# A change to a kernel

A Trainium2 kernel in raw Bass. Each change is traced through the code before it is run; then its result is given, and at the end why.

## The inputs

From the reference program:

~~~python
D_MODEL = 1024
BATCH = 1
SEQ = 512
DEPTH = 2
DEC_BATCH = 8
DEC_SEQ = 1
PAST_LEN = 4096
PAGE_SIZE = 128
N_EVEN = (DEPTH + 1) // 2
N_ODD = DEPTH // 2
GLA_HEADS = 4
GLA_DK = D_MODEL // 16
GLA_DV = D_MODEL // 8
GLA_K_WIDTH = GLA_HEADS * GLA_DK
GLA_V_WIDTH = GLA_HEADS * GLA_DV
GATE_RANK = 16
GATE_NORMALIZER = 16.0
POOL_WINDOWS = (2, 4, 8, 16)
POOL_GROUPS = len(POOL_WINDOWS)
POOL_WIDTH = D_MODEL // 2
POOL_GROUP_WIDTH = POOL_WIDTH // POOL_GROUPS
POOL_BUF = max(POOL_WINDOWS) - 1
EVEN_IN = 2 * GLA_K_WIDTH + 2 * GLA_V_WIDTH + GATE_RANK + POOL_WIDTH
RET_HEADS = 4
RET_DK = D_MODEL // RET_HEADS
RET_DV = 2 * RET_DK
RET_QK_WIDTH = RET_HEADS * RET_DK
RET_V_WIDTH = RET_HEADS * RET_DV
ODD_IN = 2 * RET_QK_WIDTH + 2 * RET_V_WIDTH
ROPE_BASE = 10000.0
D_FF = -(-8 * D_MODEL // (3 * 256)) * 256
CHUNK = 64
EPS = 1e-6
kernel_name = "hybrid_gla_pool_retnet_step"
_drawn_inputs = setup_inputs
def setup_inputs(seed: int = 0) -> dict:
    key = jax.random.key(seed)
    ks = jax.random.split(key, 24)
    f32 = jnp.float32
    def nrm(k, shape, scale):
        return jax.random.normal(k, shape, f32) * scale
    return {
        "x_prompt": nrm(ks[0], (BATCH, SEQ, D_MODEL), 1.0),
        "x_sample": nrm(ks[1], (DEC_BATCH, DEC_SEQ, D_MODEL), 1.0),
        "state_gla": nrm(ks[2], (N_EVEN, DEC_BATCH, GLA_HEADS, GLA_DK, GLA_DV), 0.5),
        "state_pool": nrm(ks[3], (N_EVEN, DEC_BATCH, POOL_BUF, POOL_WIDTH), 1.0),
        "state_ret": nrm(ks[4], (N_ODD, DEC_BATCH, RET_HEADS, RET_DK, RET_DV), 1.0),
        "norm_mix": 1.0 + nrm(ks[5], (DEPTH, D_MODEL), 0.02),
        "norm_ffn": 1.0 + nrm(ks[6], (DEPTH, D_MODEL), 0.02),
        "norm_final": 1.0 + nrm(ks[7], (D_MODEL,), 0.02),
        "w_in_even": nrm(ks[8], (N_EVEN, D_MODEL, EVEN_IN), D_MODEL ** -0.5),
        "w_gate_b": nrm(ks[9], (N_EVEN, GATE_RANK, GLA_K_WIDTH), GATE_RANK ** -0.5),
        "b_gate": nrm(ks[10], (N_EVEN, GLA_K_WIDTH), 0.1),
        "gla_gain": 1.0 + nrm(ks[11], (N_EVEN, GLA_DV), 0.02),
        "pool_w": nrm(ks[12], (N_EVEN, POOL_GROUPS, POOL_GROUP_WIDTH, POOL_GROUP_WIDTH),
                       POOL_GROUP_WIDTH ** -0.5),
        "pool_scale": 1.0 + nrm(ks[13], (N_EVEN, POOL_WIDTH), 0.02),
        "w_out_even": nrm(ks[14], (N_EVEN, GLA_V_WIDTH + POOL_WIDTH, D_MODEL),
                          (GLA_V_WIDTH + POOL_WIDTH) ** -0.5),
        "w_in_odd": nrm(ks[15], (N_ODD, D_MODEL, ODD_IN), D_MODEL ** -0.5),
        "w_out_odd": nrm(ks[16], (N_ODD, RET_V_WIDTH, D_MODEL), RET_V_WIDTH ** -0.5),
        "w_ffn_gate": nrm(ks[17], (DEPTH, D_MODEL, D_FF), D_MODEL ** -0.5),
        "w_ffn_up": nrm(ks[18], (DEPTH, D_MODEL, D_FF), D_MODEL ** -0.5),
        "w_ffn_down": nrm(ks[19], (DEPTH, D_FF, D_MODEL), D_FF ** -0.5),
    }
def setup_inputs(seed=0):
    import zlib
    import numpy as np
    out = dict(_drawn_inputs(seed))
    spreads = {}
    factors = {'norm_ffn': 2.875, 'norm_final': 2.864, 'gla_gain': 5.311, 'pool_scale': 3.709}
    for name, (base, spread) in spreads.items():
        noise = np.random.default_rng([zlib.crc32(name.encode()), seed]).standard_normal(out[name].shape)
        drawn = base * np.exp(spread * noise) if base else spread * noise
        out[name] = __import__('jax').numpy.asarray(drawn.astype(out[name].dtype))
    for name, factor in factors.items():
        out[name] = (out[name] * factor).astype(out[name].dtype)
    return out
~~~

## The kernel

This version passes the check below. Parts that the changes do not touch are left out, as marked.

~~~python
from contextlib import ExitStack
import numpy as np
import concourse.bass as bass
from concourse import mybir
F32 = mybir.dt.float32
F32R = mybir.dt.float32r
ACT = mybir.ActivationFunctionType
ALU = mybir.AluOpType
ds = bass.ds
P = 128
DM, KT = 1024, 8
NP_, NS, T = 512, 8, 520
HT = T // 2
BLK = NP_ // P
FT = 22
CH = 64
NCH = NP_ // CH
W_FULL, W_DOWN = 2048, 11 * P
HEADS = 4
EPS = 1e-6
N_E, N_EO, N_F, N_D, N_OI, N_OO = 8, 4, FT, 16, 24, 8
# ... lines 22 to 25 left out
C_OI = C_D[0] + N_D
C_OO = C_OI + N_OI
# ... lines 28 to 33 left out
M_EO = len(E_ORDER)
M_F = [M_EO + 8, 0]
M_D = [M_F[0] + 2 * FT, 0]
M_OI = M_D[0] + 8
# ... lines 38 to 43 stand in the diff
    at = nc.alloc_sbuf_tensor_at
    cursor = [16544]
    def fixed(name, shape, dt):
        t = at(name, shape, dt, offset=cursor[0])
        cursor[0] += (int(np.prod(shape[1:])) * 4 + 31) // 32 * 32
        return t
    TB = T * 4
    raw = [fixed(f"raw{i}", [P, W_FULL], F32) for i in range(2)]
    whi = [fixed(f"whi{i}", [P, W_FULL], F32R) for i in range(2)]
    wlo = [fixed(f"wlo{i}", [P, W_FULL], F32R) for i in range(2)]
    x = fixed("x", [P, KT, T], F32)
    h = [fixed("h_hi", [P, KT, T], F32R), fixed("h_lo", [P, KT, T], F32R)]
# ... lines 56 to 63 stand in the diff
    rr = fixed("rr", [P, 20], F32)
    R, TOP = cursor[0], 229344
    def region(name, shape, dt, off):
        size = int(np.prod(shape[1:])) * 4
        assert R + off + size <= TOP, (name, R + off + size - TOP)
        return at(name, shape, dt, offset=R + off), off + size
# ... lines 70 to 75 left out
    states, _ = region("states", [P, 2, NCH, P], F32, o)
    ex, o = region("ex", [P, 2, T], F32, o3)
    kdtok, _ = region("kdtok", [P, BLK, 256], F32, o3)
# ... lines 79 to 81 left out
    gsil, _ = region("gsil", [P, 4, T], F32, o)
# ... lines 83 to 85 left out
    evs, _ = region("evs", [NS, 512], F32, o)
# ... lines 87 to 99 left out
    pout, o = region("pout", [P, 4, NS + 1, 15], F32, o)
    o32, oh = region("o32", [P, 16, T], F32, 0)
    o_lo, _ = region("o_lo", [P, 16, T], F32R, 0)
    o_hi, _ = region("o_hi", [P, 16, T], F32R, oh)
# ... lines 104 to 109 stand in the diff
    ktok, o = region("ktok", [P, BLK, 256], F32, o)
    rg, o = region("rg", [P, 4, T], F32, o)
# ... lines 112 to 119 stand in the diff
        ps = [ctx.enter_context(nc.psum_tensor(f"ps{i}", [P, 2, 512], F32)) for i in range(2)]
        ax = [ctx.enter_context(nc.psum_tensor(f"ax{i}", [P, 512], F32)) for i in range(4)]
        s_raw = [sem("raw0_loaded"), sem("raw1_loaded")]
        s_whi, s_wlo = sem("weights_hi"), sem("weights_lo")
        s_mm, s_out, s_half = sem("mtile_done"), sem("mtile_taken"), sem("half_mtile_done")
        s_x = [sem(f"x{i}_loaded") for i in range(4)]
        s_vec, s_ones, s_id, s_wa = sem("vec_loaded"), sem("ones_loaded"), sem("ident_loaded"), sem("wa_loaded")
        s_reset, s_wgb, s_gsl, s_poolw, s_pbuf, s_invc = [sem(n + "_loaded") for n in
                                                         ("reset", "wgb", "gs", "poolw", "pbuf", "invc")]
        s_eps = sem("eps_set")
        s_hhi, s_hlo = sem("h_hi_written"), sem("h_lo_written")
        s_sq, s_acc = sem("x_squared"), sem("squares_summed")
        s_ms, s_rt, s_rr, s_bc, s_rstd = (sem("mean_square"), sem("rms"), sem("rms_inverted"),
                                          sem("rstd_spread"), sem("rstd_written"))
        s_sg, s_hid, s_hidhi, s_hidlo = sem("silu_gate"), sem("hidden"), sem("hidden_hi"), sem("hidden_lo")
        s_wah, s_wal, s_z1, s_sp, s_la, s_b, s_eb, s_enb = [sem(n) for n in (
            "wa_hi_written", "wa_lo_written", "z_written", "softplus_step", "log_decay", "decay_summed",
            "decay_exp", "decay_exp_inv")]
        s_qe, s_ke, s_dl, s_edl, s_kd, s_gsd = [sem(n) for n in (
            "q_decayed", "k_decayed", "decay_to_end", "decay_to_end_exp", "k_decayed_to_end", "gla_dec_decayed")]
        s_vt, s_vtc, s_at, s_atc, s_am = [sem(n) for n in (
            "gla_v_turned", "gla_v_taken", "gla_att", "gla_att_taken", "gla_att_masked")]
        s_kt, s_ktc, s_vb, s_dn, s_u, s_st = [sem(n) for n in (
            "gla_kv_turned", "gla_kv_taken", "gla_v_spread", "gla_dec_state", "gla_chunk_kv", "gla_states")]
        s_o, s_oc, s_od, s_odc, s_osq = [sem(n) for n in (
            "gla_o", "gla_o_taken", "gla_dec_o", "gla_dec_o_taken", "gla_o_squared")]
        s_oms, s_ort, s_orr, s_obc, s_on = [sem(n) for n in (
            "gla_ms", "gla_rms", "gla_rms_inverted", "gla_rstd_spread", "gla_o_normed")]
        s_gs, s_og, s_ophi, s_oplo = sem("gla_silu"), sem("gla_gated"), sem("op_hi_written"), sem("op_lo_written")
        s_pl, s_pm, s_rows = sem("pool_step"), sem("pooled"), sem("pool_rows_written")
        s_es = sem("even_stores")
        r_cs, r_csr, r_d = sem("ret_tables_loaded"), sem("ret_tables_scaled"), sem("ret_decay_loaded")
        r_rp, r_rot, r_ks = sem("ret_rope_products"), sem("ret_rotated"), sem("ret_dec_k")
        r_tr, r_trc, r_sc, r_p = sem("ret_turned"), sem("ret_turned_taken"), sem("ret_scores"), sem("ret_probs")
        r_pv, r_pvc, r_st, r_stc, r_sto = [sem(n) for n in (
            "ret_pv", "ret_pv_taken", "ret_state", "ret_state_taken", "ret_state_stored")]
        r_in = [sem(f"ret_dec_in{i}") for i in range(4)]
# ... lines 157 to 168 stand in the diff
        def flat(t, i):
            return t[:, ds(i, 1), :].rearrange("p a n -> p (a n)")
        def two(t):
            return t[:].rearrange("p (b n) -> p b n", b=2)
        def mt(m):
            return ps[m % 2][:, :, 0:HT]
        def want(eng, s, v):
            if not isinstance(v, int) or v > 0:
                eng.wait_ge(s, v)
# ... lines 178 to 181 left out
        def _(sp):
            def load(c, slot, src, idx, n):
                if not isinstance(c, int) or c >= 2:
                    sp.wait_ge(s_whi, c - 1)
                    sp.wait_ge(s_wlo, c - 1)
                sp.dma_start(raw[slot][:, 0:n],
                             src[ds(idx, 1)].rearrange("a p n -> p (a n)")).then_inc(s_raw[slot], 16)
# ... lines 189 to 223 left out
        def _(act):
# ... lines 225 to 274 left out
            def pool_hi(q):
                act.wait_ge(s_mm, E_AT[f"p{q}"] + 1)
                act.activation(halves(op_hi, 4 + q), mt(E_AT[f"p{q}"]), ACT.Copy,
                               scale=vec[:, V_PS + q:V_PS + q + 1]).then_inc(s_ophi, 1)
# ... lines 279 to 307 left out
            act.activation(rt[:], ax[3][:, 64:84], ACT.Sqrt, bias=eps[:, 0:1], scale=8.0).then_inc(s_ort, 1)
            for q in range(HEADS):
                act.wait_ge(s_og, q + 1)
                act.activation(op_hi[:, q, :], tmp[q][:], ACT.Copy).then_inc(s_ophi, 1)
# ... lines 312 to 315 left out
            def ffn(l):
                c0, m0, d0, dm = C_F[l], M_F[l], C_D[l], M_D[l]
                nrm = 1 + 2 * l
                def pair(i, size, first=False):
                    for j in range(2):
# ... lines 321 to 324 left out
                        act.wait_ge(s_out, m0 + 2 * n + 1)
                        want(act, s_hid, g)
                        act.activation(t1[:], t0[:], ACT.Silu).then_inc(s_sg, 1)
# ... lines 328 to 330 left out
                        act.activation(flat(hid_hi, n), t3[:], ACT.Copy).then_inc(s_hidhi, 1)
# ... lines 332 to 335 left out
                def down(m, size):
                    if size:
                        hi(d0 + 2 * m + 2, 0, size, (s_half, KT * l + m + 1))
                    if l == 0:
                        h_hi(2, m, (s_out, dm + m + 1))
                    if size:
                        hi(d0 + 2 * m + 3, 1, size, (s_mm, dm + m + 1))
                with act.Fori(0, KT - 1) as m:
# ... lines 344 to 363 stand in the diff
                def chunk(n):
                    hi(C_OI + 6 * hh + n + 2, n % 2, W_FULL, (s_mm, m0 + 2 * n + 2))
# ... lines 366 to 394 stand in the diff
                    settled()
                    for b in range(2):
# ... lines 397 to 404 stand in the diff
                    act.activation(o32[:, ds(4 * hh + q, 1), 0:NP_].rearrange("p a n -> p (a n)"), ax[q % 2][:],
                                   ACT.Copy).then_inc(r_pvc, 1)
                def state(q):
                    act.wait_ge(r_st, 2 * hh + q + 1)
                    act.activation(rst[:, q, :], ax[q][:], ACT.Copy).then_inc(r_stc, 1)
# ... lines 410 to 431 stand in the diff
                    h_hi(3, n, (s_out, M_OO + n + 1))
                    hi(C_OO + n + 2, j, W_FULL, (s_mm, M_OO + n + 1))
            ffn(1)
            root(4)
        @block.vector
        def _(dve):
            def lo(c, slot, size):
                dve.wait_ge(s_whi, c + 1)
                dve.tensor_tensor(wlo[slot][:, 0:size], raw[slot][:, 0:size], whi[slot][:, 0:size].bitcast(F32),
                                  ALU.subtract).then_inc(s_wlo, 1)
            def h_lo(n, m):
                dve.wait_ge(s_hhi, 8 * n + m + 1)
                dve.scalar_tensor_tensor(out=flat(h[1], m), in0=flat(x, m), scalar=gain(n, m),
                                         in1=flat(h[0], m).bitcast(F32), op0=ALU.mult,
                                         op1=ALU.subtract).then_inc(s_hlo, 1)
# ... lines 447 to 449 left out
            def taken(m, par, out, other=None, op=ALU.mult):
                dve.wait_ge(s_mm, m + 1)
                dve.tensor_tensor(out, ps[par][:, :, 0:HT], two(rstd) if other is None else other, op).then_inc(s_out, 1)
            dve.wait_ge(s_wah, 1)
            dve.tensor_tensor(wa_lo[:], wa_raw[:], wa_hi[:].bitcast(F32), ALU.subtract).then_inc(s_wal, 1)
# ... lines 455 to 617 left out
            def ffn(l):
                c0, m0, d0, dm = C_F[l], M_F[l], C_D[l], M_D[l]
                def pair(i, size, first=False):
                    for j in range(2):
                        n = 2 * i + j
                        g = FT * l + n
                        if first and j == 0:
# ... lines 625 to 628 left out
                            else:
                                for q in range(4):
                                    dve.wait_ge(r_so[q], 16 * HEADS * NS // 4)
# ... lines 632 to 634 left out
                        dve.wait_ge(s_out, m0 + 2 * n + 2)
                        dve.wait_ge(s_sg, g + 1)
                        want(dve, s_hidhi, g)
                        dve.tensor_tensor(t3[:], t2[:], t1[:], ALU.mult).then_inc(s_hid, 1)
                        lo(c0 + n + 2, j, size)
                        dve.wait_ge(s_hidhi, g + 1)
                        dve.tensor_tensor(flat(hid_lo, n), t3[:], flat(hid_hi, n).bitcast(F32),
                                          ALU.subtract).then_inc(s_hidlo, 1)
# ... lines 643 to 658 left out
                down(KT - 1, (dm + 1) % 2, W_FULL if l == 0 else 0)
            ffn(0)
            def finish_invert(hp):
# ... lines 662 to 676 stand in the diff
                def chunk(n):
                    lo(C_OI + 6 * hh + n + 2, n % 2, W_FULL)
                if first:
                    invert(2)
                    dve.wait_ge(s_rstd, 3)
                    dve.wait_ge(r_cs, 16)
# ... lines 683 to 695 stand in the diff
                    want(dve, r_sg, 4 * hh)
                    for u in range(2):
                        dve.wait_ge(s_mm, m0 + t + u + 1)
# ... lines 699 to 708 stand in the diff
                rope(4, rq, 0)
# ... lines 710 to 722 stand in the diff
                    dve.wait_ge(r_d, 16 * (hh + 1))
# ... lines 724 to 761 stand in the diff
                    residual(M_OO + n, (M_OO + j) % 2, n)
                    h_lo(3, n)
                    lo(C_OO + n + 2, j, W_FULL)
# ... lines 765 to 767 left out
            for m in range(KT):
                dve.scalar_tensor_tensor(out=x[:, m, :], in0=x[:, m, :], scalar=gain(4, m), in1=rstd[:], op0=ALU.mult,
                                         op1=ALU.mult).then_inc(s_y, 1)
        @block.gpsimd
        def _(pool):
            pool.memset(eps[:], EPS).then_inc(s_eps, 1)
            def squares(n, m, ready):
                pool.wait_ge(*ready)
                if m == 0:
                    if n:
                        pool.wait_ge(s_ms, n)
                    pool.tensor_tensor(acc[:], x[:, m, :], x[:, m, :], ALU.mult).then_inc(s_acc, 1)
                else:
                    pool.wait_ge(s_acc, 8 * n + m)
                    pool.tensor_tensor(sq[:], x[:, m, :], x[:, m, :], ALU.mult).then_inc(s_sq, 1)
                    pool.wait_ge(s_sq, 7 * n + m)
                    pool.tensor_tensor(acc[:], acc[:], sq[:], ALU.add).then_inc(s_acc, 1)
# ... lines 785 to 798 left out
            pool.wait_ge(s_mm, E_AT["p3"] + 1)
            for q in range(HEADS):
# ... lines 801 to 804 left out
                pool.tensor_tensor((sq, acc)[q % 2][:], ev[:, q, :], ev[:, q, :], ALU.mult).then_inc(s_osq, 1)
# ... lines 806 to 809 left out
            def dec_load(hh, b):
                pool.dma_start(sring[:, b % 4, :, :].rearrange("p t n -> p (t n)"),
                               io["ret_in"][ds(4 * b + hh, 1)].rearrange("a p n -> p (a n)")).then_inc(r_in[b % 4], 16)
            def finish_squares(hp):
                pool.wait_ge(r_osc, hp + 1)
                for q in range(4):
                    dst = acc if q == 0 else sq
                    src = flat(o32, 4 * hp + q)
                    if q:
                        pool.wait_ge(r_acc, 4 * hp + q)
                    pool.tensor_tensor(dst[:], src, src, ALU.mult).then_inc(r_sq if q else r_acc, 1)
                    if q:
                        pool.wait_ge(r_sq, 3 * hp + q)
                        pool.tensor_tensor(acc[:], acc[:], sq[:], ALU.add).then_inc(r_acc, 1)
            def head(hh, last=False):
                first = isinstance(hh, int) and hh == 0
                if not first:
                    finish_squares(hh - 1)
                for b in range(NS):
                    pool.wait_ge(r_sn, 8 * hh + b + 1)
                    pool.sem_inc(s_pstep, 1)
                    pool.dma_start(io["ret_s"][ds(4 * b + hh, 1)].rearrange("a p n -> p (a n)"),
                                   sring[:, b % 4, :, :].rearrange("p t n -> p (t n)")).then_inc(r_so[b % 4], 16)
# ... lines 833 to 839 stand in the diff
                        pool.wait_ge(r_p, 4 * hh + 4)
                        pool.sem_inc(s_pstep, 1)
                        pool.dma_start(dec[:], io["dec"][ds(hh + 1, 1)].rearrange("a p n -> p (a n)")).then_inc(r_d, 16)
                pool.wait_ge(r_stc, 2 * hh + 2)
                pool.sem_inc(s_pstep, 1)
# ... lines 845 to 850 stand in the diff
            pool.wait_ge(s_ms, 3)
            head(0)
            with pool.Fori(1, HEADS - 1) as hh:
                head(hh)
            head(HEADS - 1, last=True)
            finish_squares(HEADS - 1)
            pool.wait_ge(r_ms, 4)
            for n, m0 in ((3, M_OO), (4, M_D[1])):
                for m in range(KT):
# ... lines 860 to 866 stand in the diff
                    if before:
                        before(kx)
                    for q, (a, b) in enumerate(((0, 0), (0, 1), (1, 0))):
                        for t in range(2):
                            ins = pe.matmul(ps[par][:, t, 0:HT], lhs(a, kw), rhs[b][:, kx, HT * t:HT * t + HT],
# ... lines 872 to 878 stand in the diff
                return lhs
            KS = [(k, k) for k in range(KT)]
            def mean_square(src, col, sem_):
                for i, (a, _, _) in enumerate(BLOCKS):
                    ins = pe.matmul(ax[3][:, col + i:col + i + 1], src[:, a:a + P], ones[:, 0:1], start=True, stop=True)
# ... lines 884 to 1045 left out
            for n in range(N_EO):
                pe.wait_ge(s_wlo, C_EO + n + 1)
                for j in range(2):
                    m = M_EO + 2 * n + j
                    product(m, m % 2, EO_KS, weights(n % 2, P * j, 256), (op_hi, op_lo), True, True,
                            before=(lambda k: pe.wait_ge(s_oplo, (k - 4 if k >= 4 else k + 4) + 1)) if n + j == 0 else None)
            def norm_inside(n):
                def after(k):
# ... lines 1054 to 1058 left out
            def ffn(l):
                c0, m0, d0, dm = C_F[l], M_F[l], C_D[l], M_D[l]
                def pair(i, first=False):
                    for j in range(2):
                        n = 2 * i + j
                        pe.wait_ge(s_wlo, c0 + n + 1)
                        for u in range(2):
                            start = first and j == 0 and u == 0
                            product(m0 + 2 * n + u, (m0 + u) % 2, KS, weights(j, P * u, 256), h, True, True,
                                    before=h_ready(1 + 2 * l) if start else None,
                                    after=norm_inside(1 + 2 * l) if start else None)
# ... lines 1070 to 1075 left out
                with pe.Fori(0, KT // 2) as i:
                    for u in range(2):
                        m = 2 * i + u
                        for half in range(2):
                            pe.wait_ge(s_wlo, d0 + 2 * m + half + 1)
                            product(dm + m, (dm + u) % 2, [(k, 11 * half + k) for k in range(11)], weights(half, 0, P),
# ... lines 1082 to 1093 stand in the diff
            def finish_spread(hp):
                pe.wait_ge(r_rr, hp + 1)
                spread(2, 72, 0, r_bc)
            def head(hh):
                m0 = M_OI + 12 * hh
                first = isinstance(hh, int) and hh == 0
                def tile_(t):
                    if t % 2 == 0:
                        pe.wait_ge(s_wlo, C_OI + 6 * hh + t // 2 + 1)
                    start = first and t == 0
                    product(m0 + t, (M_OI + t) % 2, KS, weights((t // 2) % 2, P * (t % 2), 256), h, True, True,
                            before=h_ready(2) if start else None, after=norm_inside(2) if start else None)
                def turn_v(b):
# ... lines 1107 to 1109 left out
                    else:
                        pe.wait_ge(r_trc, 7 * hh + b - 1)
                    pe.wait_ge(s_out, m0 + 4)
                    for q in range(4):
                        ins = pe.transpose(ax[b % 2][:, P * q:P * q + P], rv[:, q, P * b:P * b + P], ident[:])
# ... lines 1115 to 1122 stand in the diff
                def scores(j):
                    pe.wait_ge(r_rot, 4 * hh + 4)
                    pe.wait_ge(*((r_trc, 7 * hh + 3 + j) if j < 2 else (r_p, 4 * hh + j - 1)))
                    for t in range(2):
                        ins = pe.matmul(ax[j % 2][:, 0:NP_ - P * j], rk[:, t, P * j:P * j + P], rq[:, t, P * j:NP_],
# ... lines 1128 to 1136 left out
                def pv(q):
                    pe.wait_ge(*((r_trc, 7 * hh + 6 + q) if q < 2 else (r_pvc, 4 * hh + q - 1)))
                    at_ = 0
                    for j in range(BLK):
                        n = NP_ - P * j
                        ins = pe.matmul(ax[q % 2][:, P * j:NP_], vtok[:, j, P * q:P * q + P], prob[:, at_:at_ + n],
                                        start=(j == 0), stop=(j == BLK - 1))
                        at_ += n
                    ins.then_inc(r_pv, 1)
                def state(q):
                    pe.wait_ge(r_pvc, 4 * hh + 3 + q)
                    for j in range(BLK):
                        ins = pe.matmul(ax[q][:], ktok[:, j, P * q:P * q + P], vtok[:, j, :], start=(j == 0), stop=(j == BLK - 1))
                    ins.then_inc(r_st, 1)
# ... lines 1151 to 1179 stand in the diff
                spread_v(0)
# ... lines 1181 to 1222 stand in the diff
def columns(w, n):
    k = w.shape[0] // P
    return w.reshape(k, P, -1, n).transpose(2, 1, 0, 3).reshape(-1, P, k * n)
def down_chunks(w):
# ... lines 1227 to 1229 left out
    return np.stack([g, u], axis=3).transpose(2, 1, 0, 3, 4).reshape(FT, P, W_FULL)
def tables():
# ... lines 1232 to 1238 left out
    dec = np.stack([np.where(t >= s, g ** np.maximum(t - s, 0).astype(np.float64), 0.0) / 16 for g in gamma]).astype(f)
    kscale = np.stack([g ** (NP_ - 1.0 - P * b - np.arange(P)) / 16 for g in gamma for b in range(BLK)], axis=1)
    gm = np.tile(gamma[None, :], (P, 1))
    reset = np.ones((P, NP_), f)
    reset[:, ::CH] = 0
# ... lines 1244 to 1250 stand in the diff
    v = {k: np.asarray(a) for k, a in inputs.items()}
    c = tables()
    tiles = lambda a: a.reshape(-1, P).T
    we, wo = v["w_in_even"][0], v["w_in_odd"][0]
    cols = []
    for hh in range(HEADS):
# ... lines 1257 to 1292 left out
~~~

## The check

Each version is built for the chip and then run in the instruction-level simulator with its race detector on. The run must end, and the outputs must be finite and agree with the reference within bounds. A version can fail by a data race, a semaphore race, a deadlock, NaN or inf, wrong values, a read of memory that it has not written, or a refusal by the build. The simulator fills memory that was never written with NaN and refuses most reads of bytes that still belong to an earlier tile. The race detector takes semaphore waits and drains, with what follows from them, as order. Queue order serves between TensorE's matmuls and transposes, except in the row-tile case below; on another engine it does not order a compute instruction's write after an earlier compute instruction's read, whatever the distance. It also counts as data races, when nothing orders them, two engines on one PSUM bank and 32-partition quadrant, reads included; two matmuls from different row tiles of one tiling mode into one bank and quadrant; and two Pool instructions in which different Q7 cores both read or both write the same 16 partitions, the cores being counted from each operand's start partition. A wait on an engine's compute instruction covers its earlier compute instructions. Most reads of SBUF or PSUM bytes last written under another tensor's name are refused, padding included.

## Change 1, to the kernel above

~~~diff
--- before.py
+++ after.py
@@ -38,6 +38,7 @@
 M_OO = M_OI + 48
 M_F[1] = M_OO + 8
 M_D[1] = M_F[1] + 2 * FT
+OO_ORDER = [8, 9, 10, 11, 4, 5, 0, 1, 2, 3, 6, 7, 12, 13, 14, 15]
 AFTER_O, AFTER_OD = "g2", "g3"
 V_GAIN, V_GLA, V_PS, V_BG, V_KS, V_GM, V_N = 0, 40, 41, 45, 47, 63, 67
 def build(nc, io):
@@ -56,8 +57,9 @@
     rstd, acc, sq, rs, t0, t1, t2, t3 = [fixed(n, [P, T], F32)
                                          for n in ("rstd", "acc", "sq", "rs", "t0", "t1", "t2", "t3")]
     tmp = [t0, t1, t2, t3]
+    RS_OFF = cursor[0] - 5 * ((TB + 31) // 32 * 32)
     ident = fixed("ident", [P, P], F32)
-    ones = fixed("ones", [P, 8], F32)
+    ones = fixed("ones", [P, 16], F32)
     vec = fixed("vec", [P, V_N], F32)
     eps = fixed("eps", [P, 8], F32)
     rt = fixed("rt", [P, 20], F32)
@@ -104,6 +106,7 @@
     rq, o = region("rq", [P, 2, T], F32, oh)
     rst, _ = region("rst", [P, 2, 512], F32, o)
     rk, o = region("rk", [P, 2, T], F32, o)
+    PROB_OFF = o
     prob, _ = region("prob", [P, 1280], F32, o)
     rv, o = region("rv", [P, 4, T], F32, o)
     vtok, o = region("vtok", [P, BLK, 512], F32, o)
@@ -112,8 +115,15 @@
     dec, o = region("dec", [P, NP_], F32, o)
     cs, o = region("cs", [P, 2, T], F32, o)
     sring, o = region("sring", [P, 4, 2, 512], F32, o)
-    vs, o = region("vs", [NS, 512], F32, o)
+    vs, o = region("vs", [64, 512], F32R, o)
     ks, o = region("ks", [P, 2, NS], F32, o)
+    qs, o = region("qs", [P, 2, NS], F32, o)
+    vsel, o = region("vsel", [P, NS], F32R, o)
+    osel, o = region("osel", [P, P + NS], F32R, o)
+    TAIL = 5632
+    assert TAIL >= 1280 * 4 and TAIL + 2048 <= 4 * TB
+    th, _ = region("th", [P, 512], F32R, PROB_OFF + TAIL)
+    tl = at("tl", [P, 512], F32R, offset=RS_OFF)
     with ExitStack() as ctx:
         def sem(name):
             return ctx.enter_context(nc.semaphore(name))
@@ -157,12 +167,16 @@
         r_so = [sem(f"ret_dec_stored{i}") for i in range(4)]
         r_g, r_vb, r_sn, r_os, r_osc = [sem(n) for n in (
             "ret_dec_decayed", "ret_v_spread", "ret_dec_state", "ret_dec_o", "ret_dec_o_taken")]
+        r_z = sem("ret_dec_v_zeroed")
+        r_vl, r_sel, r_ta, r_qs, r_th, r_tl, r_osr, r_ot, r_rc = [sem(n) for n in (
+            "ret_dec_v_lo", "ret_selectors", "ret_dec_q0", "ret_dec_qsum", "ret_dec_sum_hi", "ret_dec_sum_lo",
+            "ret_dec_o_rows", "ret_dec_o_turned", "ret_rstd_copied")]
         r_sq, r_acc, r_ms, r_rt, r_rr, r_bc = [sem(n) for n in (
             "ret_o_squared", "ret_squares", "ret_ms", "ret_rms", "ret_rms_inverted", "ret_rstd_spread")]
         r_sg, r_on, r_gd = sem("ret_silu"), sem("ret_normed"), sem("ret_gated")
         s_ohi, s_olo = sem("o_hi_written"), sem("o_lo_written")
         s_y, s_yst = sem("y_written"), sem("y_stored")
-        s_astep, s_pstep = sem("scalar_step"), sem("gpsimd_step")
+        s_astep, s_pstep, s_tstep = sem("scalar_step"), sem("gpsimd_step"), sem("tensor_step")
         block = ctx.enter_context(nc.Block())
         def halves(t, i):
             return t[:, ds(i, 1), :].rearrange("p a (b n) -> p (a b) n", b=2)
@@ -344,20 +358,39 @@
                     down(m, W_DOWN)
                 down(KT - 1, W_FULL if l == 0 else 0)
             ffn(0)
+            act.wait_ge(s_mm, M_OI)
+            act.activation(vsel[:], ones[:, 8:16], ACT.Copy).then_inc(r_sel, 1)
+            act.wait_ge(s_out, M_OI)
+            act.activation(osel[:], rstd[:, 0:P + NS], ACT.Copy, scale=0.0).then_inc(r_sel, 1)
+            act.wait_ge(r_sel, 2)
+            act.activation(osel[:, NS - 1:NS], ones[:, 1:2], ACT.Copy).then_inc(r_sel, 1)
             def finish_o(hp):
                 act.wait_ge(r_os, 8 * hp + 8)
+                act.activation(acc[0:NS, 0:512], ax[3][0:NS, :], ACT.Copy).then_inc(r_osr, 1)
+                act.wait_ge(r_ot, hp + 1)
                 settled()
-                act.activation(o32[:, ds(4 * hp, 4), NP_:T], ax[3][:, 0:32].rearrange("p (b d) -> p d b", d=4),
+                act.activation(o32[:, ds(4 * hp, 4), NP_:T], ax[3][:, 0:32].rearrange("p (d b) -> p d b", d=4),
                                ACT.Copy).then_inc(r_osc, 1)
             def finish_root(hp):
                 act.wait_ge(r_ms, hp + 1)
                 act.activation(rt[:, 0:5], ax[3][:, 64:69], ACT.Sqrt, bias=eps[:, 0:1], scale=2.0).then_inc(r_rt, 1)
+            def finish_copy(hp):
+                act.wait_ge(r_bc, hp + 1)
+                act.activation(rs[:, 0:NP_], ax[2][:], ACT.Copy)
+                act.activation(rs[:, NP_:T], ax[3][:, 72:72 + NS], ACT.Copy).then_inc(r_rc, 1)
             def decay(hh, b):
                 n = 8 * hh + b
                 act.wait_ge(r_in[b % 4], 16 * (2 * hh + b // 4 + 1))
                 settled()
                 act.activation(sring[:, b % 4].rearrange("p t n -> p (t n)"), sring[:, b % 4].rearrange("p t n -> p (t n)"),
                                ACT.Copy, scale=vec[:, ds(V_GM + hh, 1)]).then_inc(r_g, 1)
+            def q_first(hh, b):
+                act.wait_ge(r_sn, 8 * hh + b + 1)
+                act.activation(sq[:, 0:512], sring[:, b % 4, 0, :], ACT.Copy, scale=qs[:, 0, b:b + 1]).then_inc(r_ta, 1)
+            def sum_hi(hh, b):
+                want(act, r_os, 8 * hh + b)
+                act.wait_ge(r_qs, 8 * hh + b + 1)
+                act.activation(th[:], sq[:, 0:512], ACT.Copy).then_inc(r_th, 1)
             def head(hh):
                 m0 = M_OI + 12 * hh
                 first = isinstance(hh, int) and hh == 0
@@ -366,29 +399,38 @@
                 if first:
                     root(2)
                 else:
-                    finish_o(hh - 1)
+                    q_first(hh - 1, 7)
+                    sum_hi(hh - 1, 7)
                 chunk(0)
                 if not first:
-                    finish_root(hh - 1)
+                    finish_o(hh - 1)
                 chunk(1)
                 for b in range(BLK):
                     act.wait_ge(r_tr, 7 * hh + b + 1)
                     act.activation(vtok[:, b, :], ax[b % 2][:], ACT.Copy).then_inc(r_trc, 1)
                     if b == 1:
                         chunk(2)
+                if not first:
+                    finish_root(hh - 1)
+                    finish_copy(hh - 1)
+                chunk(3)
                 act.wait_ge(r_tr, 7 * hh + 5)
-                act.activation(vs[:], ax[3][0:NS, :], ACT.Copy).then_inc(r_trc, 1)
-                chunk(3)
-                for b in range(2):
-                    decay(hh, b)
+                act.activation(vs[0:NS, :], ax[3][0:NS, :], ACT.Copy).then_inc(r_trc, 1)
+                decay(hh, 0)
+                decay(hh, 1)
                 def silu(q):
                     act.wait_ge(s_out, m0 + 8 + q + 1)
-                    act.activation(flat(rg, q), tmp[q][:], ACT.Silu).then_inc(r_sg, 1)
+                    if not first:
+                        act.wait_ge(r_gd, 4 * hh)
+                    act.activation(rg[:, q, :], tmp[q][:], ACT.Silu).then_inc(r_sg, 1)
                 silu(0)
                 decay(hh, 2)
+                q_first(hh, 0)
                 silu(1)
                 chunk(4)
+                sum_hi(hh, 0)
                 decay(hh, 3)
+                q_first(hh, 1)
                 silu(2)
                 for q in range(2):
                     act.wait_ge(r_tr, 7 * hh + 6 + q)
@@ -397,8 +439,12 @@
                         a = act.activation(ktok[:, 2 * q + b, :], ax[q][:, 256 * b:256 * b + 256], ACT.Copy,
                                            scale=vec[:, ds(V_KS + 4 * hh + 2 * q + b, 1)])
                     a.then_inc(r_trc, 1)
+                sum_hi(hh, 1)
+                q_first(hh, 2)
                 silu(3)
                 chunk(5)
+                sum_hi(hh, 2)
+                q_first(hh, 3)
                 def pv(q):
                     act.wait_ge(r_pv, 4 * hh + q + 1)
                     settled()
@@ -410,22 +456,41 @@
                 pv(0)
                 decay(hh, 4)
                 pv(1)
+                sum_hi(hh, 3)
+                q_first(hh, 4)
                 pv(2)
                 decay(hh, 5)
                 pv(3)
+                sum_hi(hh, 4)
+                q_first(hh, 5)
                 decay(hh, 6)
                 state(0)
+                sum_hi(hh, 5)
+                q_first(hh, 6)
                 decay(hh, 7)
                 state(1)
+                sum_hi(hh, 6)
             head(0)
             with act.Fori(1, HEADS) as hh:
                 head(hh)
+            q_first(HEADS - 1, 7)
+            sum_hi(HEADS - 1, 7)
+            def out_hi(n):
+                k = OO_ORDER[n]
+                act.activation(o_hi[:, k, :], o32[:, k, :], ACT.Copy).then_inc(s_ohi, 1)
+            for n in range(8):
+                out_hi(n)
+            act.wait_ge(r_sto, 16 * HEADS)
+            out_hi(8)
+            out_hi(9)
             finish_o(HEADS - 1)
+            out_hi(10)
+            out_hi(11)
             finish_root(HEADS - 1)
-            act.wait_ge(r_gd, 16)
-            act.wait_ge(r_sto, 16 * HEADS)
-            for k in range(16):
-                act.activation(o_hi[:, k, :], o32[:, k, :], ACT.Copy).then_inc(s_ohi, 1)
+            finish_copy(HEADS - 1)
+            for q in range(4):
+                act.wait_ge(r_gd, 4 * (HEADS - 1) + q + 1 if q < 2 else 16)
+                out_hi(12 + q)
             with act.Fori(0, N_OO // 2) as i:
                 for j in range(2):
                     n = 2 * i + j
@@ -662,15 +727,28 @@
                 dve.wait_ge(r_rt, hp + 1)
                 dve.reciprocal(rr[:, 0:5], rt[:, 0:5]).then_inc(r_rr, 1)
             def finish_gate(hp, q):
-                dve.wait_ge(r_bc, hp + 1)
-                dve.tensor_tensor(o32[:, ds(4 * hp + q, 1), 0:NP_].rearrange("p a n -> p (a n)"),
-                                  o32[:, ds(4 * hp + q, 1), 0:NP_].rearrange("p a n -> p (a n)"), ax[2][:], ALU.mult)
-                dve.tensor_tensor(o32[:, ds(4 * hp + q, 1), NP_:T].rearrange("p a n -> p (a n)"),
-                                  o32[:, ds(4 * hp + q, 1), NP_:T].rearrange("p a n -> p (a n)"),
-                                  ax[3][:, 72:72 + NS], ALU.mult).then_inc(r_on, 1)
+                o = flat(o32, 4 * hp + q)
+                dve.wait_ge(r_rc, hp + 1)
+                dve.wait_ge(r_sg, 4 * hp + q + 1)
+                dve.tensor_tensor(o, o, rs[:], ALU.mult).then_inc(r_on, 1)
                 dve.wait_ge(r_on, 4 * hp + q + 1)
-                dve.wait_ge(r_sg, 4 * hp + q + 1)
-                dve.tensor_tensor(flat(o32, 4 * hp + q), flat(o32, 4 * hp + q), flat(rg, q), ALU.mult).then_inc(r_gd, 1)
+                dve.tensor_tensor(o, o, flat(rg, q), ALU.mult).then_inc(r_gd, 1)
+            def new_state(hh, b):
+                dve.wait_ge(r_vb, 8 * hh + b + 1)
+                dve.wait_ge(r_g, 8 * hh + b + 1)
+                dve.wait_ge(r_ks, hh + 1)
+                for t in range(2):
+                    a = dve.scalar_tensor_tensor(out=sring[:, b % 4, t, :], in0=ax[2][:], scalar=ks[:, t, b:b + 1],
+                                                 in1=sring[:, b % 4, t, :], op0=ALU.mult, op1=ALU.add)
+                a.then_inc(r_sn, 1)
+            def q_sum(hh, b):
+                dve.wait_ge(r_ta, 8 * hh + b + 1)
+                dve.scalar_tensor_tensor(out=sq[:, 0:512], in0=sring[:, b % 4, 1, :], scalar=qs[:, 1, b:b + 1],
+                                         in1=sq[:, 0:512], op0=ALU.mult, op1=ALU.add).then_inc(r_qs, 1)
+            def sum_lo(hh, b):
+                want(dve, r_os, 8 * hh + b)
+                dve.wait_ge(r_th, 8 * hh + b + 1)
+                dve.tensor_tensor(tl[:], sq[:, 0:512], th[:].bitcast(F32), ALU.subtract).then_inc(r_tl, 1)
             def head(hh):
                 m0 = M_OI + 12 * hh
                 first = isinstance(hh, int) and hh == 0
@@ -683,13 +761,16 @@
                     for i in range(2):
                         dve.tensor_tensor(cs[:, i, :], cs[:, i, :], rstd[:], ALU.mult).then_inc(r_csr, 1)
                 for t in range(4):
+                    if t == 2 and not first:
+                        dve.wait_ge(r_os, 8 * hh)
                     taken(m0 + t, (M_OI + t) % 2, halves(rv, t))
+                    if t == 0 and not first:
+                        q_sum(hh - 1, 7)
+                        sum_lo(hh - 1, 7)
                     if t == 1:
                         chunk(0)
                     if t == 3:
                         chunk(1)
-                if not first:
-                    finish_invert(hh - 1)
                 dve.wait_ge(r_csr, 2)
                 def rope(t, dst, k):
                     want(dve, r_rot, 4 * hh + 2 * k)
@@ -699,10 +780,6 @@
                         src = ps[(M_OI + t + u) % 2][:, :, 0:HT]
                         dve.tensor_tensor(two(tmp[u]), src, halves(cs, 0), ALU.mult)
                         dve.tensor_tensor(two(tmp[2 + u]), src, halves(cs, 1), ALU.mult).then_inc(s_out, 1)
-                        if not first:
-                            for q in range(2):
-                                if k == 0:
-                                    finish_gate(hh - 1, 2 * u + q)
                     dve.wait_ge(s_out, m0 + t + 2)
                     dve.tensor_tensor(dst[:, 0, :], t0[:], t3[:], ALU.subtract).then_inc(r_rot, 1)
                     dve.tensor_tensor(dst[:, 1, :], t1[:], t2[:], ALU.add).then_inc(r_rot, 1)
@@ -710,13 +787,19 @@
                 chunk(2)
                 if not first:
                     dve.wait_ge(r_sto, 16 * hh)
+                    finish_invert(hh - 1)
                 rope(6, rk, 1)
                 chunk(3)
                 dve.wait_ge(r_rot, 4 * hh + 4)
+                dve.tensor_copy(qs[:], rq[:, :, NP_:T])
                 dve.tensor_scalar(ks[:], rk[:, :, NP_:T], 1.0 / 16, None, ALU.mult).then_inc(r_ks, 1)
+                dve.wait_ge(r_trc, 7 * hh + 5)
+                dve.wait_ge(r_z, 1)
+                dve.tensor_tensor(vs[32:32 + NS, :], ax[3][0:NS, :], vs[0:NS, :].bitcast(F32), ALU.subtract).then_inc(r_vl, 1)
+                if not first:
+                    for q in range(4):
+                        finish_gate(hh - 1, q)
                 def g_tile(q):
-                    if not first:
-                        dve.wait_ge(r_gd, 4 * hh)
                     taken(m0 + 8 + q, (M_OI + q) % 2, two(tmp[q]))
                 def probs(j):
                     dve.wait_ge(r_sc, 4 * hh + j + 1)
@@ -724,38 +807,45 @@
                     n = NP_ - P * j
                     at_ = sum(NP_ - P * i for i in range(j))
                     dve.tensor_tensor(prob[:, at_:at_ + n], ax[j % 2][:, 0:n], dec[:, 0:n], ALU.mult).then_inc(r_p, 1)
-                def new_state(b):
-                    dve.wait_ge(r_vb, 8 * hh + b + 1)
-                    dve.wait_ge(r_g, 8 * hh + b + 1)
-                    dve.wait_ge(r_ks, hh + 1)
-                    for t in range(2):
-                        a = dve.scalar_tensor_tensor(out=sring[:, b % 4, t, :], in0=ax[2][:], scalar=ks[:, t, b:b + 1],
-                                                     in1=sring[:, b % 4, t, :], op0=ALU.mult, op1=ALU.add)
-                    a.then_inc(r_sn, 1)
                 g_tile(0)
                 probs(0)
                 probs(1)
-                new_state(0)
+                new_state(hh, 0)
+                q_sum(hh, 0)
                 g_tile(1)
                 chunk(4)
                 probs(2)
                 probs(3)
-                new_state(1)
+                sum_lo(hh, 0)
+                new_state(hh, 1)
+                q_sum(hh, 1)
                 g_tile(2)
-                new_state(2)
+                sum_lo(hh, 1)
+                new_state(hh, 2)
+                q_sum(hh, 2)
                 g_tile(3)
                 chunk(5)
-                for b in range(3, 8):
-                    new_state(b)
+                for b in range(2, 7):
+                    sum_lo(hh, b)
+                    new_state(hh, b + 1)
+                    if b < 6:
+                        q_sum(hh, b + 1)
             head(0)
             with dve.Fori(1, HEADS) as hh:
                 head(hh)
+            q_sum(HEADS - 1, 7)
+            sum_lo(HEADS - 1, 7)
+            def out_lo(n):
+                k = OO_ORDER[n]
+                dve.wait_ge(s_ohi, n + 1)
+                dve.tensor_tensor(o_lo[:, k, :], o32[:, k, :], o_hi[:, k, :].bitcast(F32), ALU.subtract).then_inc(s_olo, 1)
+            for n in range(12):
+                out_lo(n)
             finish_invert(HEADS - 1)
             for q in range(4):
                 finish_gate(HEADS - 1, q)
-            for k in range(16):
-                dve.wait_ge(s_ohi, k + 1)
-                dve.tensor_tensor(o_lo[:, k, :], o32[:, k, :], o_hi[:, k, :].bitcast(F32), ALU.subtract).then_inc(s_olo, 1)
+            for n in range(12, 16):
+                out_lo(n)
             with dve.Fori(0, N_OO // 2) as i:
                 for j in range(2):
                     n = 2 * i + j
@@ -833,7 +923,7 @@
                     if b + 3 < NS or not last:
                         if b or not first:
                             pool.wait_ge(r_so[(b + 3) % 4], 16 * (2 * hh + (b + 3) // 4))
-                            pool.wait_ge(r_os, 8 * hh + b)
+                            pool.wait_ge(r_qs, 8 * hh + b)
                             pool.sem_inc(s_pstep, 1)
                         dec_load(hh + (b + 3) // NS, (b + 3) % NS)
                     if b == 1 and not last:
@@ -845,6 +935,7 @@
                 pool.dma_start(io["ret_p"][ds(hh, 1)].rearrange("a p n -> p (a n)"),
                                rst[:].rearrange("p t n -> p (t n)")).then_inc(r_sto, 16)
             pool.wait_ge(s_mm, M_OI)
+            pool.memset(vs[:].bitcast(F32), 0.0).then_inc(r_z, 1)
             pool.dma_start(dec[:], io["dec"][0]).then_inc(r_d, 16)
             for b in range(3):
                 dec_load(0, b)
@@ -860,7 +951,7 @@
                     squares(n, m, (s_out, m0 + m + 1))
         @block.tensor
         def _(pe):
-            def product(m, par, ks_, lhs, rhs, first, last, before=None, after=None):
+            def product(m, par, ks_, lhs, rhs, first, last, before=None, after=None, count=True):
                 if first:
                     want(pe, s_out, m - 1)
                 for n, (kw, kx) in enumerate(ks_):
@@ -872,7 +963,8 @@
                                             start=(first and n == 0 and q == 0), stop=(last and n == len(ks_) - 1 and q == 2))
                     if after:
                         after(n)
-                ins.then_inc(s_mm if last else s_half, 1)
+                if count:
+                    ins.then_inc(s_mm if last else s_half, 1)
             def weights(slot, col, cols, rows=None):
                 def lhs(a, k):
                     return (whi, wlo)[a][slot][:, k * cols + col:k * cols + col + P]
@@ -1082,12 +1174,21 @@
                                     (hid_hi, hid_lo), half == 0, half == 1, before=hid_ready if u == 0 else None)
             ffn(0)
             def dec_out(hh, b):
-                pe.wait_ge(r_sn, 8 * hh + b + 1)
+                if b == 0:
+                    pe.wait_ge(r_vl, hh + 1)
+                    if isinstance(hh, int) and hh == 0:
+                        pe.wait_ge(r_sel, 3)
+                pe.wait_ge(r_tl, 8 * hh + b + 1)
+                for part in (th, tl):
+                    ins = pe.matmul(ax[3][:], osel[:, NS - 1 - b:NS - 1 - b + P], part[:], start=(b == 0 and part is th),
+                                    stop=(b == NS - 1 and part is tl))
+                ins.then_inc(r_os, 1)
+            def turn_out(hp):
+                pe.wait_ge(r_osr, hp + 1)
+                pe.sem_inc(s_tstep, 1)
                 for d in range(4):
-                    for t in range(2):
-                        ins = pe.matmul(ax[3][:, 4 * b + d:4 * b + d + 1], sring[:, b % 4, t, P * d:P * d + P],
-                                        rq[:, t, NP_ + b:NP_ + b + 1], start=(t == 0), stop=(t == 1))
-                ins.then_inc(r_os, 1)
+                    ins = pe.transpose(ax[3][:, NS * d:NS * d + NS], acc[0:NS, P * d:P * d + P], ident[0:NS, 0:NS])
+                ins.then_inc(r_ot, 1)
             def finish_sum(hp):
                 pe.wait_ge(r_acc, 4 * hp + 4)
                 mean_square(acc, 64, r_ms)
@@ -1115,8 +1216,7 @@
                     ins.then_inc(r_tr, 1)
                 def turn_vs():
                     if not first:
-                        pe.wait_ge(r_osc, hh)
-                        pe.wait_ge(r_gd, 4 * hh)
+                        pe.wait_ge(r_rc, hh)
                     for q in range(4):
                         ins = pe.transpose(ax[3][0:NS, P * q:P * q + P], rv[:, q, NP_:T], ident[:])
                     ins.then_inc(r_tr, 1)
@@ -1151,29 +1251,34 @@
                 def spread_v(b):
                     want(pe, r_sn, 8 * hh + b)
                     if b == 0:
-                        pe.wait_ge(r_trc, 7 * hh + 5)
+                        pe.wait_ge(r_vl, hh + 1)
                         if first:
+                            pe.wait_ge(r_sel, 3)
                             pe.wait_ge(s_rstd, 3)
-                    pe.matmul(ax[2][:], ident[0:NS, b:b + 1].to_broadcast([NS, P]), vs[:], start=True, stop=True).then_inc(r_vb, 1)
+                    pe.matmul(ax[2][:], vsel[0:64, b:b + 1].to_broadcast([64, P]), vs[:], start=True, stop=True).then_inc(r_vb, 1)
                 tile_(0)
                 if not first:
+                    dec_out(hh - 1, 6)
+                tile_(1)
+                if not first:
                     dec_out(hh - 1, 7)
-                tile_(1)
                 tile_(2)
                 if not first:
-                    finish_sum(hh - 1)
+                    turn_out(hh - 1)
                 tile_(3)
-                if not first:
-                    finish_spread(hh - 1)
                 tile_(4)
                 turn_v(0)
                 turn_v(1)
                 tile_(5)
                 turn_v(2)
                 turn_v(3)
+                if not first:
+                    finish_sum(hh - 1)
                 tile_(6)
+                if not first:
+                    finish_spread(hh - 1)
+                tile_(7)
                 turn_vs()
-                tile_(7)
                 tile_(8)
                 scores(0)
                 scores(1)
@@ -1181,42 +1286,52 @@
                 tile_(9)
                 scores(2)
                 scores(3)
-                dec_out(hh, 0)
                 spread_v(1)
                 tile_(10)
                 turn_k(0)
                 turn_k(1)
-                dec_out(hh, 1)
+                dec_out(hh, 0)
                 spread_v(2)
                 tile_(11)
+                dec_out(hh, 1)
+                spread_v(3)
                 pv(0)
                 pv(1)
                 dec_out(hh, 2)
-                spread_v(3)
+                spread_v(4)
                 pv(2)
+                pv(3)
                 dec_out(hh, 3)
-                spread_v(4)
-                pv(3)
-                dec_out(hh, 4)
                 spread_v(5)
                 state(0)
-                dec_out(hh, 5)
+                dec_out(hh, 4)
                 spread_v(6)
                 state(1)
-                dec_out(hh, 6)
+                dec_out(hh, 5)
                 spread_v(7)
             head(0)
             with pe.Fori(1, HEADS) as hh:
                 head(hh)
-            dec_out(HEADS - 1, 7)
-            finish_sum(HEADS - 1)
-            finish_spread(HEADS - 1)
-            with pe.Fori(0, N_OO // 2) as i:
+            last = HEADS - 1
+            def out_part(n, a, b, after=None):
+                if a == 0:
+                    pe.wait_ge(s_wlo, C_OO + n + 1)
+                product(M_OO + n, (M_OO + n) % 2, [(k, k) for k in OO_ORDER[a:b]], weights(n % 2, 0, P), (o_hi, o_lo),
+                        a == 0, b == 16, before=(lambda k: pe.wait_ge(s_olo, OO_ORDER.index(k) + 1)) if n == 0 else None,
+                        after=after, count=b == 16)
+            out_part(0, 0, 12, lambda n: {1: lambda: dec_out(last, 6), 5: lambda: dec_out(last, 7),
+                                          9: lambda: turn_out(last)}.get(n, lambda: None)())
+            out_part(1, 0, 12)
+            finish_sum(last)
+            finish_spread(last)
+            out_part(0, 12, 16)
+            out_part(1, 12, 16)
+            with pe.Fori(1, N_OO // 2) as i:
                 for j in range(2):
                     n = 2 * i + j
                     pe.wait_ge(s_wlo, C_OO + n + 1)
-                    product(M_OO + n, (M_OO + j) % 2, [(k, k) for k in range(16)], weights(j, 0, P), (o_hi, o_lo), True,
-                            True, before=(lambda k: pe.wait_ge(s_olo, k + 1)) if j == 0 else None)
+                    product(M_OO + n, (M_OO + j) % 2, [(k, k) for k in OO_ORDER], weights(j, 0, P), (o_hi, o_lo), True,
+                            True)
             ffn(1)
             norm_sum(4)
             norm_spread(4)
@@ -1244,7 +1359,9 @@
     inv = np.stack([1.0 / np.minimum(2 << g, np.arange(16) + 1.0) for g in range(4)])
     return dict(cs=cs, dec=dec, kscale=kscale.astype(f), gm=gm.astype(f), reset=reset,
                 invc=np.tile(inv[None], (P, 1, 1)).astype(f), ident=np.eye(P, dtype=f),
-                ones=np.full((P, 8), 1.0 / DM, f))
+                ones=np.concatenate([np.full((P, 1), 1.0 / DM), np.ones((P, 7)),
+                                     (np.arange(P)[:, None] % 32 == np.arange(8)) & (np.arange(P)[:, None] < 64)],
+                                    axis=1).astype(f))
 def kernel(**inputs):
     import concourse.bacc as bacc
     from concourse.bass_utils import run_bass_kernel_spmd
~~~

### Trace

1. Hunks in order.
   - `OO_ORDER` reorders the contraction.
   - `RS_OFF` is five slots back from the cursor, the start of `rs`. `ones` grows to 16 columns.
   - New tiles: `vs` [64,512] F32R, `qs`, `vsel`, `osel`, `th` (inside `rv`) and `tl` (over `rs`).
   - New semaphores are `r_z`, `r_vl` … `r_rc` and `s_tstep`.
   - ACT gains selectors, a row form of `finish_o`, `finish_copy`, `q_first`, `sum_hi` and `out_hi`.
   - DVE gains `q_sum`, `sum_lo`, `vs[32:40]` and `out_lo`; `finish_gate` reads `rs`.
   - Pool waits on `r_qs` and memsets `vs`.
   - PE gets `count`, a row-accumulating `dec_out` in `ax[3]`, `turn_out`, a new schedule and `out_part`.
   - The host array `ones` gets selector columns.

2. Does `th` damage `rv` or `prob`? `prob` covers bytes 0–5120 from PROB_OFF and `th` covers 5632–7680, while `rv` starts at the same offset with 2080 bytes per tile. So `th` lies in `rv` tiles 2 and 3. The next head writes those only after `if t == 2 and not first: dve.wait_ge(r_os, 8 * hh)`. In the other direction, `sum_hi(hh, 0)` follows ACT's wait `r_tr, 7 * hh + 5`, the last reading of `rv`. The share is ordered.

3. Does `tl` meet `rs`? `tl` takes 2048 of 2080 bytes. `finish_copy` writes all 520 columns of `rs` before `finish_gate` reads them, so the name is right. DVE's later `tl` write waits `r_th`, ACT's `th` waits `r_qs`, and that `q_sum` follows `finish_gate` on DVE. PE's last `tl` read raises `r_os` to 8, which `finish_o` awaits. Ordered both ways.

4. Is `sq` safe between ACT, DVE and Pool? `q_first(b+1)` waits `r_sn` for b+1, and DVE issues that `new_state` after `sum_lo(b)`, which itself waited for `sum_hi(b)`. Pool's `finish_squares` waits `r_osc`, after `r_os` 8. `q_first(hh, 0)` follows `finish_root`'s `r_ms`, after Pool's last addition. Nothing is left open.

5. Are the operands legal? `vs[32:32 + NS, :]` is written from `ax[3]` (PSUM) and `vs[0:NS]` (SBUF): one SBUF tensor input, so the two-quadrant hang of the Trainium skill's VectorE page does not arise, and only one input is in PSUM as its PSUM page demands. `osel[:, NS - 1 - b:NS - 1 - b + P]` runs from 7:135 (b=0) to 0:128 (b=7), inside 136 columns. Column 7 holds 1.0, so b lands in output row b.

6. Is the `vs` memset ordered against its users? DVE has `dve.wait_ge(r_z, 1)`. ACT's `vs[0:NS, :]` copy waits only `r_tr` 5. In the printed lines no wait leads from Pool's memset to that ACT write: `r_d` and `r_in` are met later on ACT and DVE, and `s_ms` follows squares issued earlier on Pool. SP's program and part of `turn_v` are left out, so a hidden path cannot be excluded. This is a possible unordered write pair.

7. Does the steady loop advance, with hh=1? The last `dec_out` in head 0 is `dec_out(0, 5)`, so `r_os` is 6. PE does `tile_(0)`, then `dec_out(0, 6)`, which needs `r_tl` 7; `sum_lo(0, 6)` stands in head 0 and needed `r_os` 6. `r_os` becomes 7. ACT's `sum_hi(0, 7)` needs 7. DVE takes tile 0, then does `q_sum(0, 7)` and `sum_lo(0, 7)`, also needing 7. PE's `tile_(1)` needs only `s_out` m0, then `dec_out(0, 7)` gives 8. `turn_out` follows after `tile_(2)`, whose weights were made two chunks earlier. The crucial point is that `dec_out(hh - 1, 6)` waits for nothing that stands behind `sum_lo(7)`.

8. The middle of that head: ACT runs through the turned V blocks before `finish_root`; PE's `finish_sum` follows `turn_v(3)`, and `finish_spread` follows `tile_(6)`. DVE's `finish_invert` sits before `rope(6)`, and `tile_(7)` needs `s_out` m0+6, from `rope(4)`. ACT's `chunk(3)` waits m0+8, after `tile_(7)`. No cycle here.

9. Does the tail do the same? After head 3 the count is `r_os` = 24 + 6 = 30.
   - ACT: `q_first(HEADS - 1, 7)`, then `sum_hi(HEADS - 1, 7)`, whose `want(act, r_os, 8 * hh + b)` is 24 + 7 = 31. Only after it come `out_hi(n)`, the increments of `s_ohi`.
   - DVE: `q_sum(HEADS - 1, 7)`, then `sum_lo(HEADS - 1, 7)`, with `want(dve, r_os, 31)`, and only then `out_lo(n)`, which raises `s_olo`.
   - PE: the next work is `out_part(0, 0, 12, …)`. With n == 0 its `before` is `pe.wait_ge(s_olo, OO_ORDER.index(k) + 1)`. The first k is 8, index 0, so PE waits `s_olo` ≥ 1.

10. Could the 31st `r_os` come from elsewhere? `r_os` is raised only in `dec_out`. `dec_out(last, 6)` stands in the `after` table at key 1, and `product` calls `after(n)` behind the matmuls of index 1, following waits for `s_olo` 1 and 2. So PE waits `s_olo` 1 from DVE's `out_lo(0)`; DVE is held at `r_os` ≥ 31; that increment stands behind PE's wait. ACT is held by the same 31, so `s_ohi` stays at 0 as well.

11. Could `s_olo` already be positive? Its name is `o_lo_written`, and the old `o_lo` loop is removed; the printed increments are only in `out_lo`. Could `want` skip the wait? It skips only for an integer not above 0, and 31 is above. The cycle stands on every schedule.

12. Remaining: the `o_hi` slots. Slots 8–11 cover `vtok` and the start of `ktok`, done by `r_st`; slots 2 and 3 follow `r_sto`; slots 6 and 7 (over `th`) follow `finish_o`; slots 13–15 over `rg` wait `r_gd` 14 and 16. These close, though the tail never reaches them.

13. Weighing: the tail cycle between PE (`s_olo` 1) and ACT and DVE (`r_os` 31) is certain from printed lines. The `vs` pair of step 6 comes earlier in time, but it rests partly on lines not shown, so it ranks second. The forecast is a hang after the last retention head, at the start of the output projection.

Verdict before the run: it deadlocks (chance of passing: 3 in 100).

### Result

The version failed with a data race.

~~~text
RaceCondition: Single-core race (core 0)
WRITE(vs_116) without proper synchronization with prior op WRITE(vs_116) which is Pool instruction #67, but this WRITE is only synchronized with Pool instructions through #66.
Prior Instruction I-2880 :  PL Memset wait:S[mtile_done]>=83 out=[dt.float32@vs_116_set:[[512, 64], [1, 512]]] mode=Const constant=0  update:S[ret_dec_v_zeroed]++1
Current Instruction I-756 : ACT Activation wait:S[ret_turned]>=5 out=[dt.float32r@vs_116_set:[[512, 8], [1, 512]]] in=[dt.float32@ax3_set:[[512, 8], [1, 512]], 0, 1, 0] func=ActivationFunctionType.Copy  update:S[ret_turned_taken]++1
~~~

## Trying a fix

Step 6 found it: `I-2880` is Pool's `vs` memset, #67; `I-756` is ACT's first `vs[0:NS, :]` copy, with Pool seen only through #66 and no `r_z` wait. ACT needs that wait. Steps 9 and 10 name a hidden second fault: `dec_out(last, 6)` must precede `out_part`.

~~~diff
--- before.py
+++ after.py
@@ -416,4 +416,5 @@
                 chunk(3)
                 act.wait_ge(r_tr, 7 * hh + 5)
+                act.wait_ge(r_z, 1)
                 act.activation(vs[0:NS, :], ax[3][0:NS, :], ACT.Copy).then_inc(r_trc, 1)
                 decay(hh, 0)
@@ -1320,5 +1321,6 @@
                         a == 0, b == 16, before=(lambda k: pe.wait_ge(s_olo, OO_ORDER.index(k) + 1)) if n == 0 else None,
                         after=after, count=b == 16)
-            out_part(0, 0, 12, lambda n: {1: lambda: dec_out(last, 6), 5: lambda: dec_out(last, 7),
+            dec_out(last, 6)
+            out_part(0, 0, 12, lambda n: {5: lambda: dec_out(last, 7),
                                           9: lambda: turn_out(last)}.get(n, lambda: None)())
             out_part(1, 0, 12)
~~~

The memset needs nothing from the new heads, so ACT's wait ends and orders the pair. In the tail `r_tl` 31 comes from head 3; `dec_out(last, 6)` then gives `r_os` 31 and frees `sum_hi` and `sum_lo`, hence `s_ohi` and `s_olo`. `dec_out(last, 7)` and `turn_out` need only counts within reach. The risk is another race in the reused tiles or left-out lines that the early stop hid. Chance of passing: 77 in 100.

The patched version passed the check.

The pass bears out both repairs together: ACT's copy is now ordered behind the memset, and the run gets through the tail. It is a cure, though the patched version was not run on a chip. The `r_z` wait in heads 1 to 3 adds nothing, since `r_z` stays at 1. Given up is the place of `dec_out(last, 6)` inside the first projection product. Neither hunk was run alone.

## Why change 1 failed

The deciding rule is the check's: two writes of the same bytes by different engines need a path of semaphore waits or drains between them. Before the change `vs` had only ACT's copy as its writer, so there was no such pair. DVE's wait on `r_z` comes behind its wait for that copy and could not order it. For the second fault the rule is that no engine may wait for a count whose increment stands, through other engines, behind its own wait.

On a chip, a late memset would zero the copied high rows. The Trainium skill's architecture page calls unsynchronized access to the same memory a real hazard. The memset is released at `mtile_done` ≥ 83 and the copy comes many products later, so whether a chip would ever meet it is unclear (not run).

The trace in hindsight. Step 6 found the exact pair. Step 13 then ranked it second because hidden lines might order it. That doubt was largely closable: `r_z` is declared in the diff, so unchanged left-out lines cannot wait on it, and the Pool increments printed just after the memset, `r_d` and `r_in`, are awaited on DVE and ACT only after the `vs` copy. The race lies in head 0, the cycle only after head 3, and the detector stops at the first fault it meets.

The cycle of steps 9 to 11 holds on the printed lines, but no run showed it: the race ended the first run, and the patched version lacks the cycle. There `dec_out(last, 6)` stands before `out_part` and gives `r_os` 31 with no `s_olo` wait, and `dec_out(last, 7)` at index 5 needs `r_tl` 32, which DVE then reaches.

To carry over. When a change adds a one-time memset under a new semaphore, list every engine that writes or reads those bytes and find each one's path from that semaphore; a wait on one engine that stands after another engine's write does not order that write. Where a race and a later hang are both found, the race met earlier in the program is what gets reported.
